# Hybrid dilated-attention and retention block with gated merge and squared-ReLU MLP

A Trainium2 kernel in Tile, and a series of changes to it. Each change is traced through the code, then its result is given.

The kernel normalises the input and projects it, runs twelve dilated attention heads and four retention heads, merges the two branches through sigmoid gates, applies `w_out`, and ends with a squared-ReLU MLP. Large products such as `pb` and `up` go through `product`, a scheme of seven half-size products N1 to N7 per unit. `split` divides an operand into a high and a low `float32r` part for TensorE. TensorE keeps program order under `manual_schedule`, and `pipe.at` and `events` place the other work between products. ScalarE and VectorE empty PSUM and split operands, while DMAs park intermediates in DRAM tensors such as `on_d`, `pa_d` and `h_d`. The framework orders each read and write by the order in which the code traces them, and pools such as `ext`, `pm2` and `core` hand out the slots.

## The inputs

The reference program's inputs, by name, type and shape:

~~~text
x: float32 [1, 1024, 1024]
norm1_g: float32 [1, 1024]
w_in: float32 [1, 1024, 12800]
q_norm_g: float32 [1, 12, 128]
k_norm_g: float32 [1, 12, 128]
ret_gn_g: float32 [1, 2048]
ret_gn_b: float32 [1, 2048]
w_proj_a: float32 [1, 512, 1024]
w_proj_b: float32 [1, 2048, 1024]
w_out: float32 [1, 1024, 1024]
norm2_g: float32 [1, 1024]
w_up: float32 [1, 1024, 4096]
w_down: float32 [1, 4096, 1024]
~~~

## The kernel

This version passes the check below. Parts that the changes do not touch are left out, as marked.

~~~python
import math
from contextlib import ExitStack
import numpy as np
import concourse.bass as bass
import concourse.tile as tile
from concourse import mybir
from concourse._compat import with_exitstack
F = mybir.dt.float32
R = mybir.dt.float32r
AF = mybir.ActivationFunctionType
OP = mybir.AluOpType
PSUM = bass.MemoryType.PSUM
DRAM = bass.MemoryType.DRAM
P = 128
S = 1024
D = 1024
NT = S // P
KT = D // P
HEADS = 12
SLOTS = 4
DH = 128
RH = 4
DK = 256
DV = 512
C = 128
NF = 16
FF = 4096
UW = 1024
EPS = 1e-6
BIG = 1e30
DIL = (1, 4, 16)
class Weights:
    WB = 6
    RAW = 3
    A, B, C, D = (0, 1), (2, 3), 5, 4
    def __init__(self, nc, rawp, wp, split):
        self.nc, self.rawp, self.wp, self.split = nc, rawp, wp, split
        self.raw, self.used, self.next = [], set(), 0
# ... lines 39 to 66 left out
        def step():
            h, l = self.buffer(buf)
            self.split(h[:, :w], l[:, :w], self.raw[r][:, :w])
            self.units[n] = h, l
            self.used.add(r)
# ... lines 72 to 81 left out
            def step():
                if isinstance(buf, tuple):
                    if not kept:
                        kept["D"] = self.buffer(buf[0])
                    h, l = (x[:, 512 * buf[1]:512 * buf[1] + 512] for x in kept["D"])
                else:
                    h, l = self.buffer(buf)
                self.split(h, l, self.raw[r][:, cols], key[0] == "up" and key[1] < 2 and key[2] != "A")
                self.units[key] = h, l
                if then:
                    then()
# ... lines 93 to 126 left out
                def step(r=r, ends=ends, buf=buf, key=key, pin=c > 0):
                    h, l = self.buffer(buf)
                    self.split(h, l, self.raw[r], pin)
                    self.units[key] = h, l
                    self.used.update(ends)
# ... lines 132 to 134 left out
    def buffer(self, b):
        if b in self.places:
            return self.places[b]
        return tuple(self.wp.tile([P, UW], R, name=f"{x}{b}", bufs=1) for x in ("wh", "wl"))
    def load(self):
# ... lines 140 to 147 left out
        raw = (self.more if b == self.RAW else self.rawp).tile([P, UW], F, name=f"raw{b}", bufs=1)
# ... lines 149 to 152 left out
    def pump(self, most=99):
        while most > 0 and self.next < len(self.steps) and self.next != self.limit:
            before, r, step = self.steps[self.next]
            if before - self.done:
                return
            while len(self.raw) <= r:
                if not self.load():
                    return
            if self.clock < self.born[r] + self.lag:
                return
            step()
            self.next += 1
            while self.load():
                pass
            most -= 1
    def take(self, count):
        lo = self.taken
        self.taken += count
        return list(range(lo, lo + count))
# ... lines 172 to 178 left out
    def free(self, *ids):
        self.done.update(ids)
        if self.pace is None:
            self.pump()
# ... lines 183 to 186 left out
class Pipe:
    def __init__(self, nc):
# ... lines 189 to 191 left out
        self.due = {}
    def at(self, lag, *fns):
        self.due.setdefault(self.slot + lag, []).extend(fns)
    def group(self, ps, terms, after=None, first=True):
        n = len(terms)
        def mm(x, y, start, stop):
            self.nc.tensor.matmul(ps, x, y, start=start, stop=stop, skip_group_check=not first)
        for i, (xh, xl, yh, yl) in enumerate(terms):
# ... lines 200 to 202 left out
            if after:
                after(i)
    def step(self, ps, terms, ends=None, first=True):
        fns = self.due.pop(self.slot, [])
        n, m = len(terms), len(fns)
        place = {}
        for j, fn in enumerate(fns):
            place.setdefault(min(n - 1, (j + 1) * n // (m + 1)), []).append(fn)
        def after(i):
            for fn in place.get(i, []):
                fn()
            if ends and i in ends:
                ends[i]()
        self.group(ps, terms, after, first)
        self.slot += 1
        self.tick()
OPERAND = {"N1": ("A", 0), "N2": ("A", 1), "N6": ("B", 0), "N3": ("B", 1), "N5": ("C", 0), "N7": ("C", 1),
           "N4": ("D", 0)}
DOWN = ("N6", "N5", "N7", "N3", "N4", "N1", "N2")
DOWN_ORDER = (("N6", False), ("N5", False), ("N1", True), ("N7", False), ("N2", True), ("N3", False), ("N4", False))
BANK = {"N1": "a", "N2": "a", "N6": "b", "N7": "b", "N4": "b", "N5": "d", "N3": "d"}
# ... lines 224 to 233 left out
def hybrid_block(ctx: ExitStack, tc: tile.TileContext, a: dict, out: bass.AP):
    nc = tc.nc
    ctx.enter_context(tc.manual_schedule(engines={mybir.EngineType.PE}))
    def pool(stack, name, bufs, side="left", **kw):
        return stack.enter_context(tc.tile_pool(name=name, bufs=bufs, side=side, reuse_waits="tile", **kw))
# ... lines 239 to 243 left out
    dram = ctx.enter_context(tc.tile_pool(name="dram", bufs=1, space=DRAM))
    mm = ctx.enter_context(tc.tile_pool(name="mm", bufs=3, space=PSUM))
    tr = ctx.enter_context(tc.tile_pool(name="tr", bufs=2, space=PSUM))
    ms = ctx.enter_context(tc.tile_pool(name="ms", bufs=3, space=PSUM))
    acc_d = dram.tile([S, HEADS, DH + 2], F, name="acc_d")
    oa_d = dram.tile([SLOTS, P, S], F, name="oa_d")
    sg_d = dram.tile([2, KT, P, S], F, name="sg_d")
    rqk_d = dram.tile([RH, 2, 2, P, S], F, name="rqk_d")
    sr_d = dram.tile([NF, P, S], F, name="sr_d")
    on_d = dram.tile([RH, 14, P, 512], F, name="on_d")
    yl_d = dram.tile([4, P, 512], F, name="yl_d")
    pa_d = dram.tile([KT, P, S], F, name="pa_d")
    pb_d = dram.tile([KT, P, S], F, name="pb_d")
    v_d = dram.tile([3, S, 512], F, name="v_d")
    qk_d = dram.tile([HEADS, P, 2, S], F, name="qk_d")
    rs_d = dram.tile([HEADS, 2, S], F, name="rs_d")
    xs_d = dram.tile([2, P, 4 * 512], F, name="xs_d")
    h_d = dram.tile([4 * (FF // 512) + 1, P, 7, 2, P], F, name="h_d")
    y_d = dram.tile([S, D], F, name="y_d")
    def slot_of(from_):
        return from_.tile([P, 4, 512], R, name="xh"), from_.tile([P, 4, 512], R, name="xl")
    XS = {(j, i): slot_of(big) for j, i in ((0, 0), (1, 0), (1, 1))}
    def X(k, ts):
        ks = k if isinstance(k, slice) else slice(k, k + 1)
        i = ts.start // 512
# ... lines 269 to 271 left out
    def bcast_row(src):
        return bass.AP(tensor=src.tensor, offset=src.offset, ap=[[0, P], [1, D]])
    def split(dst_h, dst_l, src, pin=False):
        hi = nc.scalar.activation(dst_h, src, AF.Copy)
        if pin:
            tc.keep_in_program_order(hi)
        nc.vector.tensor_tensor(dst_l, src, dst_h.bitcast(F), op=OP.subtract)
    half = const.tile([P, 2], F, name="half")
    nc.vector.memset(half, -0.5)
    ident = const.tile([P, P], F, name="ident")
    maskT = const.tile([P, RH, P], F, name="maskT")
    rc = const.tile([P, 3, RH], F, name="rc")
    gng = const.tile([P, 2, NF], F, name="gng")
    gqk = const.tile([P, 2, HEADS], F, name="gqk")
    const.tile([P, 72], F, name="rest")
    def rsqrt(dst, src, scale):
        w = src.shape[1]
        nc.vector.tensor_scalar(dst, src, scale, EPS, op0=OP.mult, op1=OP.add)
        nc.gpsimd.tensor_tensor(dst, dst, half[:, :w], op=OP.pow)
    def halves():
        return (slice(0, 512), slice(512, 1024))
    W = Weights(nc, rawp, wp, split)
# ... lines 294 to 298 left out
    NA, NG, NQ = HEADS, KT, 2 * RH
# ... lines 300 to 310 left out
    NU, RING = FF // 256, 10
    W.add_units("up", [a["w_up"][j] for j in range(NU)])
    NC = FF // 512
# ... lines 314 to 318 left out
    def product(tag, j, name, unit, operands, pu, result):
        u = unit.setdefault(j, {})
        bank = BANK[name]
        fresh = bank not in u
        if fresh:
            u[bank] = mm.tile([P, 512], F, name="mm")
        piece, half = OPERAND[name]
        wh, wl = W[tag, j, piece]
        xh, xl = operands[name]
        terms = []
        for k in range(4):
            o = 512 * half + k * P
            terms.append((wh[:, o:o + P], wl[:, o:o + P], xh[:, k, :], xl[:, k, :]))
        pipe.step(u[bank], terms, None, fresh)
        ps = u[bank]
        lo, hi = halves()
        if name == "N1":
            u["b"] = ms.tile([P, 512], F, name="ms")
            nc.scalar.activation(u["b"], ps, AF.Copy, scale=-1.0)
        elif name == "N2":
            result(j, 0, lo, ps)
        elif name == "N6":
            u["u2"] = pu().tile([P, 512], F, name="u2")
            nc.scalar.activation(u["u2"], ps, AF.Copy)
        elif name == "N7":
            u["u3"] = pu().tile([P, 512], F, name="u3")
            nc.scalar.activation(u["u3"], ps, AF.Copy)
            nc.vector.tensor_tensor(u["u3"], u["u3"], u["d"], op=OP.subtract)
            result(j, 1, hi, u["u3"])
        elif name == "N4":
            result(j, 1, lo, ps)
        elif name == "N3":
            nc.vector.tensor_tensor(u["u2"], ps, u["u2"], op=OP.subtract)
            result(j, 0, hi, u["u2"])
        if name in ("N2", "N7", "N4", "N3"):
            W.free((tag, j, piece))
    def as_rows(slot):
        return [x.rearrange("p (s a) b -> p s (a b)", s=2) for x in slot]
    def put_transposed(xn, t, q):
        pt = tr.tile([P, 4, P], F, name="tr")
# ... lines 359 to 362 left out
    def strides(g):
        return (1, 4, 8)[g]
# ... lines 365 to 370 left out
    def has_prev(g, b):
        return b > 0 if g == 0 else (b % 2 == 1 if g == 1 else False)
    def load_heads(s, i, p2b, nt=4):
        at = p2b.tile([P, nt, 3, DH + 2], F, name="at", bufs=1)
# ... lines 375 to 383 left out
    def weigh(p2b, at, st):
        nt = at.shape[1]
        w = st["w"] = p2b.tile([P, 6, nt], F, name="w")
        st["o"] = p2b.tile([P, nt, DH], F, name="oa")
# ... lines 388 to 408 left out
    def turn_mixed(s, i, p2b, st):
        nt = st["o"].shape[1]
        pt = tr.tile([P, 4, P], F, name="tr")
        for t in range(nt):
            nc.tensor.transpose(pt[:, t, :], st["o"][:, t, :], ident)
        ot = p2b.tile([P, nt * P], F, name="oaT")
# ... lines 415 to 417 left out
    def mix_next():
        if mixing:
            mixing.pop(0)()
            if len(mixing) == 1:
                pipe.at(1, mixing.pop())
# ... lines 423 to 428 left out
    g1 = cp.tile([P, D], F, name="g1")
    row = px.tile([P, D], F, name="xn", bufs=3)
    ones = cp.tile([1, P], F, name="ones")
    xts = {}
    def load_x(t):
        xts[t] = px.tile([P, D], F, name="xt", bufs=3)
        nc.sync.dma_start(xts[t], a["x"][t * P:(t + 1) * P, :])
    xts[0] = px.tile([P, D], F, name="xt", bufs=3)
# ... lines 437 to 444 left out
    ss = px.tile([P, 4], F, name="ss")
    xn = px.tile([P, D], F, name="xn", bufs=3)
    lo, hi = halves()
    gp = [mm.tile([P, 512], F, name="mm") for _ in range(2)]
# ... lines 449 to 470 left out
    def norm1(t):
        if t not in xts:
            load_x(t)
        ss = px.tile([P, 4], F, name="ss")
        xn = px.tile([P, D], F, name="xn", bufs=3)
# ... lines 476 to 479 left out
    def values(us, ts, last, from_=mm, name="mm"):
        pm = from_.tile([P, 512], F, name=name)
# ... lines 482 to 489 left out
    def differences(k):
        x = {}
        for j, i in ((0, 0), (0, 1), (1, 1), (1, 0)):
            x[j, i] = xp.tile([P, 512], F, name=f"x{j}{i}")
# ... lines 494 to 503 left out
    for n in range(3):
        us = W.take(4)
        for t in range(NT):
# ... lines 507 to 510 left out
            if n == 1 and t == 0:
                first.close()
                ES = [slot_of(pool(gst, f"ext{i}", 1, "right")) for i in range(4)]
# ... lines 514 to 524 left out
            vt = vp.tile([P, 512], F, name="vt")
# ... lines 526 to 533 left out
    def attend(n, b, bias, qk, V, acc, core):
# ... lines 535 to 540 left out
        def scores():
            sp = tr.tile([P, 4, P], F, name="tr")[:, :nk].rearrange("p a b -> p (a b)")
# ... lines 543 to 549 left out
            s = st["p"] = core.tile([P, 2 * P], F, name="s", bufs=3)
# ... lines 551 to 558 left out
        def turned(bank):
            st["t"] = core.tile([P, 2, P], F, name="pT", bufs=2)
            nc.scalar.activation(st["t"][:, :nk], bank[:, 1:1 + nk], AF.Copy)
# ... lines 562 to 571 left out
    FIRST, EACH, PAIR = 138, 9, 2
    events = {}
    def plan_core():
        core = pool(ph, "core", 1)
        cmb = pool(ph, "cmb", 1)
        tiles = {}
        def late(ins):
            tc.keep_in_program_order(ins)
        def prepare(n):
            slot, g = heads[n]
            lo = P if g == 2 else 0
            bias = core.tile([P, 2 * P - lo], F, name=f"bias{lo}", bufs=1)
            late(nc.sync.dma_start(bias, a["c_bias"][g * SLOTS + slot][:, lo:]))
            tiles.setdefault(n, [None, [], {}, {}])[0] = bias
        def bring(n, c):
            x = core.tile([P, 2, 512], F, name="qk", bufs=2)
            rb = core.tile([P, 2, 512], F, name="rb", bufs=1)
            late(nc.sync.dma_start(x, qk_d[n, :, :, 512 * c:512 * c + 512]))
            src = rs_d[n, 0, 512 * c:512 * c + 512]
            late(nc.sync.dma_start(rb, bass.AP(tensor=src.tensor, offset=src.offset, ap=[[0, P], [S, 2], [1, 512]])))
            tiles.setdefault(n, [None, [], {}, {}])[1].append(x)
            tiles[n][2][c] = x, rb
        def scale(n, c, f):
            slot, g = heads[n]
            h = g * SLOTS + slot
            x, rb = (y[:, f] for y in tiles[n][2][c])
            late(nc.vector.scalar_tensor_tensor(x, x, gqk[:, f, h:h + 1], rb, op0=OP.mult, op1=OP.mult))
        def fetch(n, b):
            slot, g = heads[n]
            V = tiles[n][3][b // 2] = core.tile([P, 2, DH], F, name="V", bufs=4)
            late(nc.sync.dma_start(V, tokens(v_d[n // 4][:, (n % 4) * DH:(n % 4) * DH + DH], g, b)))
        def on(p, fn):
            events.setdefault(p, []).append(fn)
        pairs = {}
        def begin(n, b):
            bias, qk, _, V = tiles[n]
            if b % 2 == 0:
                pairs[n] = core.tile([P, 2, DH + 2], F, name="acc", bufs=4)
            stages.append(attend(n, b, bias, qk, V, pairs[n], core))
        stages = []
        def turned(m):
            bank = tr.tile([P, 4, P], F, name="tr")
# ... lines 614 to 620 left out
        for n in range(HEADS):
            p0 = FIRST + EACH * n
            on(p0 - (4 if n % 3 else 1), lambda n=n: prepare(n))
            for c in range(2):
                if n and not c:
                    on(p0 - 5, lambda n=n: pipe.at(0, lambda: bring(n, 0)))
                else:
                    on(p0 - 4 + (3 if n else 4) * c, lambda n=n, c=c: bring(n, c))
                for f in range(2):
                    on(p0 - 1 + 4 * c, lambda n=n, c=c, f=f: scale(n, c, f))
            for b in range(NT):
                p, m = p0 + b, NT * n + b
                if b % 2 == 0:
                    on(p, lambda n=n, b=b: fetch(n, b))
                on(p, lambda n=n, b=b: begin(n, b))
                on(p, lambda m=m: pipe.at(3, lambda: turned(m)))
                on(p, lambda m=m: pipe.at(0, stages[m][0]))
        p = FIRST + EACH * HEADS - 1
        for m in (HEADS * NT, HEADS * NT + 1):
# ... lines 640 to 644 left out
                def start(s=s, i=i, held=held):
                    held["parts"] = combine(s, i, cmb, load_heads(s, i, cmb, PAIR))
# ... lines 647 to 650 left out
    with ExitStack() as ph:
# ... lines 652 to 654 left out
        pick = sq.tile([P, 63], F, name="pick", bufs=1)
# ... lines 656 to 658 left out
        def square(n, f, i, sg):
            x = sq.tile([P, 512], F, name="x", bufs=10)
# ... lines 661 to 664 left out
        def add(n):
            if not sums:
                sums["ss"] = tr.tile([P, 4, P], F, name="tr")
            to = sums["ss"].rearrange("p a b -> p (a b)")
            for m, x in squares[n]:
                nc.tensor.matmul(to[m:m + 32], pick[:, 31 - n:63 - n], x, start=n == 0, stop=n == HEADS - 1)
            if n == HEADS - 1:
                root = sq.tile([P, 512], F, name="root", bufs=1)
                y, w = (sq.tile([P, 512], F, name=x, bufs=1) for x in ("mean", "work"))
                nc.vector.tensor_scalar(y, to, 1.0 / DH, EPS, op0=OP.mult, op1=OP.add)
                nc.scalar.activation(w, y, AF.Sqrt)
                def invert(cs):
                    tc.keep_in_program_order(nc.vector.reciprocal(root[:, cs], w[:, cs]))
                def refine():
                    nc.vector.tensor_tensor(w, root, root, op=OP.mult)
                    nc.vector.tensor_tensor(w, w, y, op=OP.mult)
                    nc.vector.tensor_scalar(w, w, -0.5, 1.5, op0=OP.mult, op1=OP.add)
                    nc.vector.tensor_tensor(root, root, w, op=OP.mult)
                for c in range(4):
                    pipe.at(2 + c, lambda c=c: invert(slice(P * c, P * c + P)))
                pipe.at(6, refine)
                def hand(n):
                    r = strides(heads[n][1])
                    for f in range(2):
                        m = 64 * f + n
                        nc.sync.dma_start(rs_d[n, f].rearrange("(r j i) -> j r i", r=r, j=2),
                                          root[m:m + 33:32].rearrange("j (r i) -> j r i", r=r))
                for n in range(HEADS):
                    events.setdefault(99 + 3 * n, []).append(lambda n=n: hand(n))
        def result(j, f, cs, src):
            if j < NA:
                i = cs.start // 512
                r = strides(heads[j][1])
                sg = sgp.tile([P, 512], F, name="sg")
                nc.scalar.activation(sg.rearrange("p (r i) -> p r i", r=r), src.rearrange("p (i r) -> p r i", r=r),
                                     AF.Copy)
                to = qk_d[j, :, f].rearrange("p (r j i) -> j p r i", r=r, j=2)[i]
                src = sg.rearrange("p (r i) -> p r i", r=r)
                nc.sync.dma_start(to, src)
                square(j, f, i, sg)
                return
            n = j - NA
            sg = src
            if n < 8:
                sg = sgp.tile([P, 512], F, name="sg")
                nc.scalar.activation(sg, src, AF.Sigmoid)
                nc.vector.tensor_tensor(sg, src, sg, op=OP.mult)
                nc.sync.dma_start(sr_d[2 * n + f, :, cs], sg)
                return
            if src.space == PSUM:
                sg = sgp.tile([P, 512], F, name="sg")
                nc.scalar.activation(sg, src, AF.Copy)
            n -= 8
            nc.sync.dma_start(sg_d[f, n, :, cs] if n < NG else rqk_d[(n - NG) // 2, (n - NG) % 2, f, :, cs], sg)
        unit = {}
        NIN = NA + NG + NQ + 8
# ... lines 721 to 736 left out
    SUMS = ("N1", "N2", "N5", "N4", "N7", "N3", "N6")
    work = [(d, cs) for d in range(KT) for cs in halves()]
    def loaded(from_, src, name):
        t = from_.tile([P, 512], F, name=name)
        nc.sync.dma_start(t, src)
        return t
    def load_sum(from_, c, name, h):
        raw = from_.tile([P, 2, 512], F, name="oraw")
        o = 2 * SUMS.index(name)
        nc.sync.dma_start(raw, on_d[2 * c + h, o:o + 2].rearrange("k p t -> p k t"))
        return raw
    def sigmoid(x):
        tc.keep_in_program_order(nc.scalar.activation(x, x, AF.Sigmoid))
    def part_sum(to, raw, h):
        split(*(x[:, 2 * h:2 * h + 2] for x in to), raw, True)
    ret = ExitStack()
    with ExitStack() as ph:
        comb, load = ExitStack(), ExitStack()
        pc = pool(comb, "pc", 2)
        p2 = pool(ret, "p22", 2, "right")
        p2b = pool(ph, "p22b", 2, "right")
        ready, gates = {}, []
        def load_chunk(n):
            if n >= RH * NT:
                return
            h, c = divmod(n, NT)
            ts = slice(c * P, (c + 1) * P)
            qk = [p2.tile([P, 2, P], F, name=x, bufs=3) for x in ("rqT", "rkT")]
            for i in range(2):
                (nc.scalar if n == 1 else nc.sync).dma_start(qk[i], rqk_d[h, i, :, :, ts].rearrange("f p t -> p f t"))
            sr = p2.tile([P, 4, P], F, name="sr", bufs=4)
            nc.sync.dma_start(sr, sr_d[4 * h:4 * h + 4, :, ts].rearrange("f p t -> p f t"))
            ready[n] = (*qk, sr)
        load_chunk(0)
        load_chunk(1)
        back = [(k, i) for k in range(4) for i in range(2)]
        places = [x for i in range(2) for x in as_rows(XS[i, 0])]
        oaS = [(places[2 * p][:, i], places[2 * p + 1][:, i]) for p in range(2) for i in range(2)]
        def load_oa(s):
            raw = pr.tile([P, S], F, name="oraw")
            nc.sync.dma_start(raw, oa_d[s])
            split(*oaS[s], raw)
        for h in range(RH):
            gC = math.exp(C * math.log(1.0 - 2.0 ** (-5.0 - h)))
            us = W.take(4) if h else first
            St = p2b.tile([P, 2, DV], F, name="St", bufs=1)
            state, firsts = {}, {}
            for c in range(NT):
# ... lines 785 to 792 left out
                def decay(c=c, h=h, it=it, qT=qT, kT=kT):
                    sp = ms.tile([P, 512], F, name="ms")
                    for f in range(2):
                        nc.tensor.matmul(sp[:, :P], kT[:, f], qT[:, f], start=(f == 0), stop=(f == 1))
                    sm = p2b.tile([P, P], F, name="sm")
                    nc.vector.tensor_tensor(sm, sp[:, :P], maskT[:, h, :], op=OP.mult)
                    it["s"] = p2.tile([P, P], R, name="smh", bufs=3), p2.tile([P, P], R, name="sml", bufs=3)
                    split(*it["s"], sm)
                    if c > 0:
                        it["q"] = p2.tile([P, 2, P], R, name="qh", bufs=3), p2.tile([P, 2, P], R, name="ql", bufs=3)
                        split(*it["q"], qT)
                    if c < NT - 1:
                        pt = tr.tile([P, 4, P], F, name="tr")
                        for f in range(2):
                            nc.tensor.transpose(pt[:, f, :], kT[:, f], ident)
                        kzh = p2b.tile([P, 2, P], R, name="kzh", bufs=3)
                        kzl = p2b.tile([P, 2, P], R, name="kzl", bufs=3)
# ... lines 810 to 813 left out
                def output(c=c, h=h, it=it, state=state):
                    po = ms.tile([P, 512], F, name="ms")
# ... lines 816 to 821 left out
                    on = p2.tile([P, DV], F, name="on")
                    nc.scalar.activation(on, po, AF.Copy)
                    st = p2.tile([P, 12], F, name="st")
# ... lines 825 to 831 left out
                def update(c=c, it=it, St=St, state=state, gC=gC):
                    if c == NT - 1:
                        return
                    for f in range(2):
                        pu = ms.tile([P, 512], F, name="ms")
                        pipe.group(pu, [(it["k"][0][:, f], it["k"][1][:, f], *it["v"])])
                        if c == 0:
                            nc.vector.tensor_copy(St[:, f, :], pu)
                        else:
                            nc.vector.scalar_tensor_tensor(St[:, f, :], St[:, f, :], gC, pu, op0=OP.mult, op1=OP.add)
                    state["h"] = p2.tile([P, 2, DV], R, name="Sh", bufs=1)
                    state["l"] = p2.tile([P, 2, DV], R, name="Sl", bufs=1)
                    for f in range(2):
                        split(state["h"][:, f, :], state["l"][:, f, :], St[:, f, :])
                def put_sums(h, c, row, x):
                    cut = slice((c % 4) * P, (c % 4 + 1) * P)
                    nc.sync.dma_start(on_d[h, row:row + x.shape[1], :, cut].rearrange("f p t -> p f t"), x)
                def turn_o(c=c, h=h, it=it, sr=sr, firsts=firsts):
                    pt = tr.tile([P, 4, P], F, name="tr")
# ... lines 851 to 853 left out
                    onT = p2.tile([P, 4, P], F, name="onE" if early else "onT", bufs=5 if early else 2)
# ... lines 855 to 864 left out
                    n6 = p2.tile([P, 2, P], F, name="n6")
# ... lines 866 to 878 left out
                it["v"] = p2.tile([P, DV], R, name="vh", bufs=3), p2.tile([P, DV], R, name="vl", bufs=3)
# ... lines 880 to 886 left out
                if h < 2:
                    if c == 1:
                        at = load_heads(SLOTS - 1, h, pc)
                    if c == 3:
                        mixing = combine(SLOTS - 1, h, pc, at)
                    mix_next()
                if h == RH - 1 and c >= 4:
                    load_oa(c - 4)
                if h == RH - 1 and 3 <= c < NT - 1:
                    d, cs = work[c - 3]
                    gates.append(loaded(pm2, sg_d[0, d, :, cs], "s0"))
                if h == RH - 1 and c == NT - 1:
                    W.lag, W.pace = 2, 1
                    raws = [(name, g, load_sum(pr, 0, name, g), -3) for name, g in (("N5", 0), ("N5", 1), ("N7", 0))]
    with ExitStack() as ph:
        ES, e1, exts = None, ExitStack(), ExitStack()
        OPB = [{"N5": XS[0, 1], "N7": XS[1, 1]}, {}]
        waiting = [("N7", 1)] + [(name, h) for name in ("N1", "N2", "N4", "N6") for h in range(2)]
        spare = []
        sigmoid(gates[0])
        for n, (d, cs) in enumerate(work):
            if not cs.start:
                ua, = W.take(1)
                uh, ul = W[ua]
            if len(gates) == n + 3 and n + 3 < len(work):
                e, es = work[n + 3]
                gates.append(loaded(pm2, sg_d[0, e, :, es], "s0"))
            for _ in range(2 if len(gates) < n + 8 else 0):
                if spare:
                    e, es = work[len(gates)]
                    gates.append(spare.pop(0))
                    nc.sync.dma_start(gates[-1], sg_d[0, e, :, es])
            pp = ms.tile([P, 512], F, name="ms")
            pipe.step(pp, [(uh[:, k * P:(k + 1) * P], ul[:, k * P:(k + 1) * P], oaS[k][0][:, cs], oaS[k][1][:, cs])
                           for k in range(SLOTS)], {SLOTS - 1: lambda: W.free(ua)} if cs.start else None)
            if n < len(work) - 1:
                s0 = gates[n + 1]
                if s0 in places:
                    gates[n + 1] = pm2.tile([P, 512], F, name="s0")
                tc.keep_in_program_order(nc.scalar.activation(gates[n + 1], s0, AF.Sigmoid))
            nc.vector.tensor_tensor(gates[n], gates[n], pp, op=OP.mult)
            nc.sync.dma_start(pa_d[d, :, cs], gates[n])
            if ES is None and not pipe.due:
                ret.close()
                more = pool(body, "more", 1, "right")
                W.more = more
                ext = pool(exts, "ext", 3, "right")
                ES = [slot_of(ext) for _ in range(3)] + [slot_of(pool(e1, "ext1", 1, "right"))]
                places = [x[:, k].bitcast(F) for x in ES[3] for k in range(4)]
                spare = list(places)
                OPB[0].update({"N1": ES[0], "N2": ES[1], "N6": ES[3], "N4": ES[2], "N3": XS[0, 0]})
                OPB[1].update({"N1": XS[1, 0], "N2": ES[0], "N6": ES[1], "N5": ES[3], "N7": XS[0, 1],
                               "N4": XS[1, 1], "N3": ES[2]})
            if raws and raws[0][0] in OPB[0] and raws[0][3] <= n - 2:
                name, h, raw, _ = raws.pop(0)
                part_sum(OPB[0][name], raw, h)
            if waiting and waiting[0][0] in OPB[0] and (n % 2 or n > 11) and len(raws) < 3:
                name, h = waiting.pop(0)
                raws.append((name, h, load_sum(pr, 0, name, h), n))
        for name, h, raw, _ in raws:
            part_sum(OPB[0][name], raw, h)
        assert not waiting
        load.close()
        YS = [XS[0, 0], XS[1, 0], ES[0], ES[1]]
        pub = pool(ph, "pub", 1)
        class parts:
            @staticmethod
            def tile(shape, dtype, name):
                return pub.tile(shape, dtype, name=name, bufs=2 if name == "u2" else 1)
        pm3 = pool(ph, "pm3", 10)
        order = [(0, "N1"), (1, "N1"), (0, "N2"), (1, "N2")]
        for j in range(6):
            order += [(j, "N6"), (j + 2, "N1"), (j, "N5"), (j, "N7"), (j + 2, "N2"), (j, "N4"), (j, "N3")]
        order += [(6, "N6"), (6, "N5"), (6, "N7"), (7, "N6"), (6, "N4"), (7, "N5"), (7, "N7"), (6, "N3"), (7, "N4"),
                  (7, "N3")]
        results = [(j, *{"N2": (0, 0), "N7": (1, 1), "N4": (1, 0), "N3": (0, 1)}[name])
                   for j, name in order if name in ("N2", "N7", "N4", "N3")]
        ahead, late = {}, {}
        def fetch(n):
            if n >= len(results):
                return
            j, f, i = results[n]
            d, cs = 2 * (j % 4) + f, halves()[i]
            if j < 4 and f:
                return
            srcs = [sg_d[1], pa_d] if j < 4 else [sg_d[1], pb_d] + [pa_d] * f
            ahead[n] = [loaded(pm3, src[d, :, cs], "s") for src in srcs]
        def keep(j, f, cs, y):
            yh, yl = (x[:, f, cs] for x in as_rows(YS[j - 4]))
            split(yh, yl, y)
        def result(j, f, cs, src):
            n = results.index((j, f, cs.start // 512))
            fetch(n + 2)
            if n + 1 in ahead:
                sigmoid(ahead[n + 1][0])
            if n not in ahead:
                y = src
                if src.space == PSUM:
                    y = pm3.tile([P, 512], F, name="s")
                    nc.scalar.activation(y, src, AF.Copy)
                nc.sync.dma_start(pb_d[2 * j + f, :, cs], y)
                return
            sgb, y, *pa = ahead.pop(n)
            if pa:
                nc.vector.tensor_tensor(y, y, src, op=OP.add)
                nc.vector.tensor_tensor(y, y, sgb, op=OP.mult)
                nc.vector.tensor_tensor(y, y, pa[0], op=OP.add)
            else:
                nc.vector.tensor_tensor(sgb, sgb, src, op=OP.mult)
                nc.vector.tensor_tensor(y, y, sgb, op=OP.add)
            if j < 4:
                nc.sync.dma_start(pb_d[2 * j + f, :, cs], y)
            elif f or cs.start:
                keep(j, f, cs, y)
            else:
                nc.sync.dma_start(yl_d[j - 4], y)
        after = {(3, "N1"): "N2", (3, "N2"): "N6", (3, "N6"): "N5", (3, "N5"): "N7", (3, "N7"): "N4", (3, "N4"): "N3"}
        free = {(3, "N3"): 4, (7, "N1"): 5, (7, "N2"): 6, (7, "N6"): 7}
        fetched = {order[order.index(at) - 3]: u for at, u in free.items()}
        todo, unit = [(c, name, k) for c, name in ((0, "N3"),) for k in range(4)], {}
        begun = []
        def load_part(c, name, k):
            return loaded(pm3, on_d[2 * c + k // 2, 2 * SUMS.index(name) + k % 2], "s")
        fetch(0)
        fetch(1)
        sigmoid(ahead[0][0])
        for i, (j, name) in enumerate(order):
            product("pb", j, name, unit, OPB[j // 4], lambda: parts, result)
            todo += [(1, after[j, name], k) for k in range(4) if (j, name) in after]
            if (j, name) == (1, "N6"):
                todo += [(1, "N1", k) for k in range(4)]
            while begun and begun[0][0] <= i - 3:
                _, c, op, k, raw = begun.pop(0)
                split(*(x[:, k] for x in OPB[c][op]), raw)
            while todo and len(begun) < 6 and (len(begun) < 2 or begun[-2][0] < i):
                begun.append((i, *todo[0], load_part(*todo.pop(0))))
            if (j, name) in free:
                u = free[j, name]
                lo, _ = halves()
                keep(u, 0, lo, late.pop(u))
            if (j, name) in fetched:
# ... lines 1028 to 1035 left out
    with ExitStack() as ph:
        cp = pool(norm2, "cp5", 1)
        pn = pool(norm2, "pn5", 2)
        g2 = cp.tile([P, D], F, name="g2")
        nc.sync.dma_start(g2, bcast_row(a["norm2_g"]))
        ssq = cp.tile([P, NT, 4], F, name="ssq")
        kept = {}
        def put(dst, cut, src):
            split(*(x[:, :, cut] for x in dst), src)
        def turn_xn(xn, t, q):
            pt = tr.tile([P, 4, P], F, name="tr")
# ... lines 1047 to 1050 left out
            if t < 4:
                x = kept[q, t] = pn.tile([P, 4, P], F, name=f"x{q}")
                nc.scalar.activation(x, pt, AF.Copy)
                put(OP7["N2" if q else "N1"], cut, x)
                return
            x0, x1 = kept[0, t - 4], kept[1, t - 4]
            if q == 0:
                x2 = kept[2] = pn.tile([P, 4, P], F, name="x2", bufs=2)
                nc.scalar.activation(x2, pt, AF.Copy)
                nc.vector.tensor_tensor(x0, x0, pt, op=OP.subtract)
                return
            x2, x3 = kept[2], x0
            if t >= 6:
                x6, x7 = (pn.tile([P, 4, P], F, name=x) for x in ("x6", "x7"))
                nc.scalar.activation(x7, pt, AF.Copy)
                nc.vector.tensor_tensor(x6, x3, x7, op=OP.add)
                put(OP7["N6"], cut, x6)
                put(OP7["N5"], cut, x3)
                def rest():
                    tc.keep_in_program_order(nc.vector.tensor_tensor(x2, x2, x7, op=OP.subtract))
                    put(OP7["N7"], cut, x2)
                    nc.vector.tensor_tensor(x1, x1, x6, op=OP.subtract)
                    put(OP7["N4"], cut, x1)
                    put(OP7["N3"], cut, x7)
                pipe.at(3 if t == 6 else 1, rest)
                return
            put(OP7["N3"], cut, pt)
            nc.vector.tensor_tensor(x2, x2, pt, op=OP.subtract)
            nc.vector.tensor_tensor(pt, x3, pt, op=OP.add)
            put(OP7["N6"], cut, pt)
            put(OP7["N5"], cut, x3)
            put(OP7["N7"], cut, x2)
            nc.vector.tensor_tensor(x1, x1, pt, op=OP.subtract)
            put(OP7["N4"], cut, x1)
        W.limit = W.first["up"] + 3
        order = [(0, t) for t in range(NT)] + [(1, t) for t in (0, 4, 1, 5, 2, 3, 6, 7)]
        ahead = []
        def load_rows(n):
            nb, t = order[n]
            ts = slice(t * P, (t + 1) * P)
            xt = pn.tile([P, 512], F, name="xr")
            nc.sync.dma_start(xt, a["x"][ts, halves()[nb]])
            y0 = None
            if nb == 1:
                y0 = pn.tile([P, 512], F, name="y0")
                nc.sync.dma_start(y0, y_d[ts, :512])
            ahead.append((xt, y0))
        load_rows(0)
        for nb in range(2):
            us = W.take(4)
            ns = halves()[nb]
            for n, t in enumerate([t for b, t in order if b == nb]):
# ... lines 1103 to 1106 left out
                pm = mm.tile([P, 512], F, name="mm")
# ... lines 1108 to 1119 left out
                if nb == 1:
                    nc.vector.tensor_tensor(ssq[:, t, 2:3], ssq[:, t, 0:1], ssq[:, t, 1:2], op=OP.add)
                    rsqrt(ssq[:, t, 3:4], ssq[:, t, 2:3], 1.0 / D)
                    xn = pn.tile([P, D], F, name="xn2")
# ... lines 1124 to 1130 left out
    with ExitStack() as ph:
        up_pool, early, sumst, row_parts = None, [], ExitStack(), []
        unit = {}
        def temps():
            nonlocal up_pool
            if up_pool is None:
# ... lines 1137 to 1139 left out
                Y.update((r, y0.tile([P, D], F, name=f"Y{r}")) for r in (0, 4))
                first = pool(sumst, "rn", 1)
                row_parts.extend(tuple(first.tile([P, 2 * P], R, name=f"r{x}{i}") for x in "hl") for i in range(4))
                up_pool = pool(ph, "p26", 2)
            return up_pool
        def result(j, f, cs, src):
            if pipe.slot <= last_turn:
                early.append((j, f, cs, src))
                return
            while early:
                result(*early.pop(0))
            q = "u3" if f and cs.start else "u2" if cs.start else ("q11", "q12")[f]
            r = src if src.space != PSUM else temps().tile([P, 512], F, name=q, bufs=2 if f else 3)
            nc.scalar.activation(r, src, AF.Relu)
            nc.scalar.activation(r, r, AF.Square)
            held[j, q] = r
            if q != "u2":
                put_operand(j, {"q11": "N1", "q12": "N2", "u3": "N4"}[q], r)
            if q == "u2":
                for name, x, y in (("N5", "u3", "u2"), ("N7", "u2", "q11"), ("N6", "q11", "N5"), ("N3", "q12", "N6")):
                    tail.append((j, name, x, y))
                    if j < NU - 1:
                        add_tail()
        held, tail = {}, []
        def add_tail():
            j, name, x, y = tail.pop(0)
            held[j, name] = temps().tile([P, 512], F, name="s", bufs=4)
# ... lines 1167 to 1177 left out
        Y = {}
        def flat(name):
            return [x.rearrange("p a b -> p (a b)") for x in OP7[name]]
# ... lines 1181 to 1187 left out
        def load_rows(b):
            if b == 0:
                for o, name in enumerate(DOWN):
                    if name in first_raw:
                        nc.sync.dma_start(first_raw[name], h_d[b, :, o].rearrange("p k q -> p (k q)"))
            elif b <= len(units):
                n = 5 if b == len(units) else 7
                nc.sync.dma_start(raws[(b - 1) % 3][:, :n * 2 * P], h_d[b, :, :n].rearrange("p o k q -> p (o k q)"))
        def part_rows(upto):
            while turns["parted"] < min(upto, len(stream)):
                i = turns["parted"]
                u, name = stream[i]
                b = u + (name not in ("N1", "N2"))
                o = DOWN.index(name)
                src = raws[(b - 1) % 3][:, o * 2 * P:(o + 1) * 2 * P] if b else first_raw[name]
                h, l = row_parts[i % RING]
                nc.scalar.activation(h, src, AF.Copy)
                nc.gpsimd.tensor_tensor(l, src, h.bitcast(F), op=OP.subtract)
                rows[u, name] = [x.rearrange("p (k q) -> p k q", k=2) for x in (h, l)]
                turns["parted"] += 1
                if name == "N4":
                    load_rows(b + 3)
        def down(u, name):
# ... lines 1211 to 1217 left out
            if fresh:
                b[bank] = mm.tile([P, 512], F, name="mm")
# ... lines 1220 to 1225 left out
            if name == "N1":
                b["b"] = ms.tile([P, 512], F, name="ms")
# ... lines 1228 to 1238 left out
            if t == 3:
                W.free(("dn", c, name))
        def weight_places(name, slot):
            for i, part in enumerate("ab"):
                W.places[name + part] = [x[:, 1024 * i:1024 * i + 1024] for x in flat(slot)]
            W.free(("place", name))
        order = strassen_order(NU)
        order.remove((2, "N1"))
        order.insert(order.index((0, "N6")), (2, "N1"))
        for j, name in order:
            if (j, name) in ((1, "N2"), (0, "N5")):
                W.limit = W.limit + 1 if j else len(W.steps) - 11 * (NC - 1)
                W.pump()
                if not j:
                    W.lag, W.pace = 2, 1
            product("up", j, name, unit, OP7, temps, result)
            if j < NU - 1:
                continue
# ... lines 1257 to 1259 left out
            if name == "N2":
                part_rows(4)
                weight_places("n2", name)
            if name == "N5":
                row_parts.extend(tuple(x[:, 2 * P * i:2 * P * (i + 1)] for x in flat(name)) for i in range(6))
                part_rows(9)
            if name == "N7":
                down(0, "N1")
            if name == "N4":
# ... lines 1269 to 1273 left out
        Y.update((r, y1.tile([P, D], F, name=f"Y{r}")) for r in (1, 5))
        raws.append(y1.tile([P, 7 * 2 * P], F, name="r2"))
        W.places["y1a"] = [y1.tile([P, UW], R, name=f"y1a{x}") for x in "hl"]
        Y.update((r, y1.tile([P, D], F, name=f"Y{r}")) for r in (3, 7, 2, 6))
# ... lines 1278 to 1286 left out
    with ExitStack() as ph:
        w1 = pool(ph, "w1", 1)
        for x in "abc":
            W.places["w1" + x] = [w1.tile([P, UW], R, name=f"w1{x}{i}") for i in "hl"]
        W.free(("place", "w1"))
        px = pool(ph, "px7", 2)
        for u in range(1, len(units)):
# ... lines 1294 to 1297 left out
            if 2 <= c < 6 and t % 2 == 0:
                r = 2 * (c - 2) + t // 2
                xr = px.tile([P, D], F, name="xr")
# ... lines 1301 to 1313 left out
def _down_quarters(w):
    c = w.shape[0] // 512
    q = w.reshape(c, 2, 2, P, 2, 512).transpose(0, 2, 4, 3, 1, 5).reshape(c, 2, 2, P, 1024)
    return np.ascontiguousarray(np.stack([q[:, 0, 0], q[:, 1, 0], q[:, 1, 1], q[:, 0, 1]], 1))
# ... lines 1318 to 1341 left out
def _layout(x, norm1_g, w_in, q_norm_g, k_norm_g, ret_gn_g, ret_gn_b, w_proj_a, w_proj_b, w_out, norm2_g, w_up,
            w_down):
    w = np.asarray(w_in)[0]
    A, Q, K, V, G = 0, 4608, 5632, 6656, 8704
    GA, GB = 10752, 11776
    def r(lo, n):
        return np.arange(lo, lo + n)
    gates = [np.concatenate([r(GA + d * P, P), r(GB + d * P, P)]) for d in range(KT)]
# ... lines 1350 to 1373 left out
def kernel(**inputs):
# ... lines 1375 to 1378 left out
    for name, v in _layout(**inputs).items():
        arrays[f"in_{name}"] = v
        aps[name] = nc.dram_tensor(f"in_{name}", v.shape, mybir.dt.from_np(v.dtype), kind="ExternalInput").ap()
    out = nc.dram_tensor("out_0", (S, D), F, kind="ExternalOutput").ap()
# ... lines 1383 to 1387 left out
~~~

## The check

Each version is built for the chip and then run in the instruction-level simulator with its race detector on. The run must end, and the outputs must be finite and agree with the reference within bounds. A version can fail by a data race (a PSUM bank conflict among them), a semaphore race, a deadlock, NaN or inf, wrong values, a read of memory that it has not written, or a refusal by the build. The simulator fills memory that was never written with NaN and refuses most reads of bytes that still belong to an earlier tile. Tile gives a tile its slot at its first write; tiles of one tag take their slots in the order in which the code first writes them, while other ready work may be reordered; a deadlock over slots is found when the kernel is built.

## Change 1, to the kernel above

This one passes the check and is taken as given; a later change starts from it.

~~~diff
--- before.py
+++ after.py
@@ -622,10 +622,7 @@
             p0 = FIRST + EACH * n
             on(p0 - (4 if n % 3 else 1), lambda n=n: prepare(n))
             for c in range(2):
-                if n and not c:
-                    on(p0 - 5, lambda n=n: pipe.at(0, lambda: bring(n, 0)))
-                else:
-                    on(p0 - 4 + (3 if n else 4) * c, lambda n=n, c=c: bring(n, c))
+                on(p0 - 4 + (3 if n else 4) * c, lambda n=n, c=c: bring(n, c))
                 for f in range(2):
                     on(p0 - 1 + 4 * c, lambda n=n, c=c, f=f: scale(n, c, f))
             for b in range(NT):
@@ -755,7 +752,7 @@
         pc = pool(comb, "pc", 2)
         p2 = pool(ret, "p22", 2, "right")
         p2b = pool(ph, "p22b", 2, "right")
-        ready, gates = {}, []
+        ready = {}
         def load_chunk(n):
             if n >= RH * NT:
                 return
@@ -892,11 +889,9 @@
                     mix_next()
                 if h == RH - 1 and c >= 4:
                     load_oa(c - 4)
-                if h == RH - 1 and 3 <= c < NT - 1:
-                    d, cs = work[c - 3]
-                    gates.append(loaded(pm2, sg_d[0, d, :, cs], "s0"))
                 if h == RH - 1 and c == NT - 1:
                     W.lag, W.pace = 2, 1
+                    gates = [loaded(pm2, sg_d[0, d, :, cs], "s0") for d, cs in work[:3]]
                     raws = [(name, g, load_sum(pr, 0, name, g), -3) for name, g in (("N5", 0), ("N5", 1), ("N7", 0))]
     with ExitStack() as ph:
         ES, e1, exts = None, ExitStack(), ExitStack()
@@ -1249,16 +1244,14 @@
             if (j, name) in ((1, "N2"), (0, "N5")):
                 W.limit = W.limit + 1 if j else len(W.steps) - 11 * (NC - 1)
                 W.pump()
-                if not j:
-                    W.lag, W.pace = 2, 1
             product("up", j, name, unit, OP7, temps, result)
             if j < NU - 1:
                 continue
             if name == "N1":
                 for b in range(3):
                     load_rows(b)
+                part_rows(4)
             if name == "N2":
-                part_rows(4)
                 weight_places("n2", name)
             if name == "N5":
                 row_parts.extend(tuple(x[:, 2 * P * i:2 * P * (i + 1)] for x in flat(name)) for i in range(6))
~~~

## Change 2, to the kernel above

~~~diff
--- before.py
+++ after.py
@@ -901,29 +901,26 @@
     with ExitStack() as ph:
         ES, e1, exts = None, ExitStack(), ExitStack()
         OPB = [{"N5": XS[0, 1], "N7": XS[1, 1]}, {}]
-        waiting = [("N7", 1)] + [(name, h) for name in ("N1", "N2", "N4", "N6") for h in range(2)]
-        spare = []
+        waiting = [("N7", 1)] + [(name, h) for name in ("N1", "N2", "N6", "N4") for h in range(2)]
+        spare, extra, gx = None, 0, ExitStack()
         sigmoid(gates[0])
         for n, (d, cs) in enumerate(work):
             if not cs.start:
                 ua, = W.take(1)
                 uh, ul = W[ua]
-            if len(gates) == n + 3 and n + 3 < len(work):
+            if len(gates) == n + 3 and n + 3 < len(work) and (spare is None or extra == 8):
                 e, es = work[n + 3]
                 gates.append(loaded(pm2, sg_d[0, e, :, es], "s0"))
             for _ in range(2 if len(gates) < n + 8 else 0):
-                if spare:
+                if spare and len(gates) < len(work):
                     e, es = work[len(gates)]
-                    gates.append(spare.pop(0))
-                    nc.sync.dma_start(gates[-1], sg_d[0, e, :, es])
+                    gates.append(loaded(spare, sg_d[0, e, :, es], "s1"))
+                    extra += 1
             pp = ms.tile([P, 512], F, name="ms")
             pipe.step(pp, [(uh[:, k * P:(k + 1) * P], ul[:, k * P:(k + 1) * P], oaS[k][0][:, cs], oaS[k][1][:, cs])
                            for k in range(SLOTS)], {SLOTS - 1: lambda: W.free(ua)} if cs.start else None)
             if n < len(work) - 1:
-                s0 = gates[n + 1]
-                if s0 in places:
-                    gates[n + 1] = pm2.tile([P, 512], F, name="s0")
-                tc.keep_in_program_order(nc.scalar.activation(gates[n + 1], s0, AF.Sigmoid))
+                sigmoid(gates[n + 1])
             nc.vector.tensor_tensor(gates[n], gates[n], pp, op=OP.mult)
             nc.sync.dma_start(pa_d[d, :, cs], gates[n])
             if ES is None and not pipe.due:
@@ -931,29 +928,25 @@
                 more = pool(body, "more", 1, "right")
                 W.more = more
                 ext = pool(exts, "ext", 3, "right")
-                ES = [slot_of(ext) for _ in range(3)] + [slot_of(pool(e1, "ext1", 1, "right"))]
-                places = [x[:, k].bitcast(F) for x in ES[3] for k in range(4)]
-                spare = list(places)
-                OPB[0].update({"N1": ES[0], "N2": ES[1], "N6": ES[3], "N4": ES[2], "N3": XS[0, 0]})
-                OPB[1].update({"N1": XS[1, 0], "N2": ES[0], "N6": ES[1], "N5": ES[3], "N7": XS[0, 1],
-                               "N4": XS[1, 1], "N3": ES[2]})
+                ES = [slot_of(ext) for _ in range(3)]
+                spare = pool(gx, "gates", 8, "right")
+                OPB[0].update({"N1": ES[0], "N2": ES[1], "N6": ES[2], "N3": XS[0, 0]})
+                OPB[1].update({"N1": XS[1, 0], "N2": ES[0], "N6": ES[1], "N5": ES[2], "N7": XS[0, 1],
+                               "N4": XS[1, 1]})
             if raws and raws[0][0] in OPB[0] and raws[0][3] <= n - 2:
                 name, h, raw, _ = raws.pop(0)
                 part_sum(OPB[0][name], raw, h)
-            if waiting and waiting[0][0] in OPB[0] and (n % 2 or n > 11) and len(raws) < 3:
+            if waiting and waiting[0][0] in (*OPB[0], "N4") and (n % 2 or n > 11) and len(raws) < 3:
                 name, h = waiting.pop(0)
                 raws.append((name, h, load_sum(pr, 0, name, h), n))
-        for name, h, raw, _ in raws:
-            part_sum(OPB[0][name], raw, h)
         assert not waiting
-        load.close()
         YS = [XS[0, 0], XS[1, 0], ES[0], ES[1]]
-        pub = pool(ph, "pub", 1)
-        class parts:
-            @staticmethod
-            def tile(shape, dtype, name):
-                return pub.tile(shape, dtype, name=name, bufs=2 if name == "u2" else 1)
-        pm3 = pool(ph, "pm3", 10)
+        def parts():
+            class pick:
+                @staticmethod
+                def tile(shape, dtype, name):
+                    return pub.tile(shape, dtype, name=name, bufs=2 if name == "u2" else 1)
+            return pick
         order = [(0, "N1"), (1, "N1"), (0, "N2"), (1, "N2")]
         for j in range(6):
             order += [(j, "N6"), (j + 2, "N1"), (j, "N5"), (j, "N7"), (j + 2, "N2"), (j, "N4"), (j, "N3")]
@@ -1007,11 +1000,22 @@
         begun = []
         def load_part(c, name, k):
             return loaded(pm3, on_d[2 * c + k // 2, 2 * SUMS.index(name) + k % 2], "s")
-        fetch(0)
-        fetch(1)
-        sigmoid(ahead[0][0])
         for i, (j, name) in enumerate(order):
-            product("pb", j, name, unit, OPB[j // 4], lambda: parts, result)
+            if i == 2:
+                gx.close()
+                ES.append(slot_of(pool(e1, "ext1", 1, "right")))
+                OPB[0]["N4"] = OPB[1]["N3"] = ES[3]
+                for op, h, raw, _ in raws:
+                    part_sum(OPB[0][op], raw, h)
+                load.close()
+                pub = pool(ph, "pub", 1)
+                pm3 = pool(ph, "pm3", 10)
+                fetch(0)
+                fetch(1)
+                sigmoid(ahead[0][0])
+            product("pb", j, name, unit, OPB[j // 4], parts, result)
+            if i < 2:
+                continue
             todo += [(1, after[j, name], k) for k in range(4) if (j, name) in after]
             if (j, name) == (1, "N6"):
                 todo += [(1, "N1", k) for k in range(4)]
~~~

The change loads later gates into an eight-slot `gates` pool, then closes it and opens `ext1` at the third product, reassigning `ES[2]` and `ES[3]` and deferring the N4 sums. Two things are to be checked: whether `ES[3]` is written only after every gate in that region has been consumed, and whether each `OPB` operand is split before its product and kept until its last one.

The `gates` pool has eight [P, 512] fp32 tiles, 8 × 2 KiB = 16 KiB per partition, and the two [P, 4, 512] tiles of `slot_of` also take 16 KiB. All sixteen trips over `work` trace their multiply into `gates[n]` and their store to `pa_d` before the product loop starts. `gx.close()` comes at `i == 2`, and the first write of `ES[3]` is the `part_sum` below it, which waits under `reuse_waits="tile"` for those tiles. Every gate is consumed first.

`raws` is a queue of at most three, and N4 is last in `waiting`. After the loop it holds only both N4 halves, and these are split at `i == 2`. Products 0 and 1 read N1; (0, "N6") is index 4 and (0, "N4") is index 9.

For the second half, `after` refills `ES[2]` with N5 after (3, "N6") and `ES[3]` with N3 after (3, "N4"). The pairs N1/N2, N2/N6, N5/N7 and N7/N4 likewise share `ES[0]`, `ES[1]`, `XS[0, 1]` and `XS[1, 1]`. The last sums, N3, are split at indices 34 and 35, before (4, "N3") at 38.

Verdict: it passes the check.

Result: the version passed the check.

## Change 3, on top of change 2

~~~diff
--- before.py
+++ after.py
@@ -931,8 +931,8 @@
                 ES = [slot_of(ext) for _ in range(3)]
                 spare = pool(gx, "gates", 8, "right")
                 OPB[0].update({"N1": ES[0], "N2": ES[1], "N6": ES[2], "N3": XS[0, 0]})
-                OPB[1].update({"N1": XS[1, 0], "N2": ES[0], "N6": ES[1], "N5": ES[2], "N7": XS[0, 1],
-                               "N4": XS[1, 1]})
+                OPB[1].update({"N1": XS[1, 0], "N2": ES[0], "N6": ES[1], "N7": XS[0, 1],
+                               "N4": XS[1, 1], "N3": ES[2]})
             if raws and raws[0][0] in OPB[0] and raws[0][3] <= n - 2:
                 name, h, raw, _ = raws.pop(0)
                 part_sum(OPB[0][name], raw, h)
@@ -1004,7 +1004,7 @@
             if i == 2:
                 gx.close()
                 ES.append(slot_of(pool(e1, "ext1", 1, "right")))
-                OPB[0]["N4"] = OPB[1]["N3"] = ES[3]
+                OPB[0]["N4"] = OPB[1]["N5"] = ES[3]
                 for op, h, raw, _ in raws:
                     part_sum(OPB[0][op], raw, h)
                 load.close()
~~~

The change swaps two operand places, so that `OPB[1]["N3"]` uses `ES[2]` and `OPB[1]["N5"]` shares `ES[3]` with `OPB[0]["N4"]`. Two things are to be checked: whether the splits into `OPB[1]["N5"]` come after (3, "N4") has read `OPB[0]["N4"]`, and whether those into `OPB[1]["N3"]` come after (3, "N6") has read `OPB[0]["N6"]`.

In `order` the block of unit 3 begins at index 4 + 21 = 25 with (3, "N6"), and (3, "N4") is index 30. `after` appends four (1, "N5", k) entries at 25. The earlier entries were begun by index 16, so `todo` is empty then. Two loads begin per index: k = 0, 1 at 25 and k = 2, 3 at 26. An entry begun at `i - 3` is split after the product of index `i`, so the N5 splits are traced at 28 and 29.

`OPB[1]["N5"]` is now `ES[3]`, which still holds `OPB[0]["N4"]`. Both high and low parts are overwritten before product 30. The framework follows the traced order, so (3, "N4") waits for these splits and multiplies the second half's N5 sums by its own weights. Everything it reads has been written, so nothing is refused.

The N3 entries are appended at index 30 and split at 34 and 35, after (3, "N6") read `ES[2]` at 25, so that place holds. The wrong product goes through `result(j, 1, lo, ps)` into `pb_d[7, :, 0:512]`, which unit 7 adds to its sum.

Verdict: it gives wrong values.

Result: the version gave wrong values.

~~~text
output 0 (1, 1024, 1024): relative error 3.240e-01 (under 2e-2 is asked for); farthest at (0, 23, 601): -226.3479461669922 for 170.17703247070312
~~~

## Change 4, on top of change 1

~~~diff
--- before.py
+++ after.py
@@ -890,35 +890,26 @@
                 if h == RH - 1 and c >= 4:
                     load_oa(c - 4)
                 if h == RH - 1 and c == NT - 1:
-                    W.lag, W.pace = 2, 1
                     gates = [loaded(pm2, sg_d[0, d, :, cs], "s0") for d, cs in work[:3]]
                     raws = [(name, g, load_sum(pr, 0, name, g), -3) for name, g in (("N5", 0), ("N5", 1), ("N7", 0))]
     with ExitStack() as ph:
         ES, e1, exts = None, ExitStack(), ExitStack()
         OPB = [{"N5": XS[0, 1], "N7": XS[1, 1]}, {}]
-        waiting = [("N7", 1)] + [(name, h) for name in ("N1", "N2", "N4", "N6") for h in range(2)]
-        spare = []
+        waiting = [("N7", 1)] + [(name, h) for name in ("N1", "N2", "N6") for h in range(2)]
+        W.lag, W.pace = 2, 1
         sigmoid(gates[0])
         for n, (d, cs) in enumerate(work):
             if not cs.start:
                 ua, = W.take(1)
                 uh, ul = W[ua]
-            if len(gates) == n + 3 and n + 3 < len(work):
-                e, es = work[n + 3]
+            if len(gates) < len(work):
+                e, es = work[len(gates)]
                 gates.append(loaded(pm2, sg_d[0, e, :, es], "s0"))
-            for _ in range(2 if len(gates) < n + 8 else 0):
-                if spare:
-                    e, es = work[len(gates)]
-                    gates.append(spare.pop(0))
-                    nc.sync.dma_start(gates[-1], sg_d[0, e, :, es])
             pp = ms.tile([P, 512], F, name="ms")
             pipe.step(pp, [(uh[:, k * P:(k + 1) * P], ul[:, k * P:(k + 1) * P], oaS[k][0][:, cs], oaS[k][1][:, cs])
                            for k in range(SLOTS)], {SLOTS - 1: lambda: W.free(ua)} if cs.start else None)
             if n < len(work) - 1:
-                s0 = gates[n + 1]
-                if s0 in places:
-                    gates[n + 1] = pm2.tile([P, 512], F, name="s0")
-                tc.keep_in_program_order(nc.scalar.activation(gates[n + 1], s0, AF.Sigmoid))
+                sigmoid(gates[n + 1])
             nc.vector.tensor_tensor(gates[n], gates[n], pp, op=OP.mult)
             nc.sync.dma_start(pa_d[d, :, cs], gates[n])
             if ES is None and not pipe.due:
~~~

The change loads every gate through `pm2` without the `spare` places, removes N4 from `waiting`, and sets `W.lag, W.pace` at the start of the next phase. Two things are to be checked: whether each `s0` load gets a `pm2` slot without waiting on work ordered behind it, and whether `OPB[0]["N4"]` in `ES[2]` holds its sums before (0, "N4") reads it.

`gates` starts with three entries, and each trip adds one until all sixteen are loaded, so trip n loads `work[n + 3]` while gates n to n + 2 are still live. Gate n - 1 had its last use, the store to `pa_d`, in the trip before. That is four `s0` tiles at a time, as in the first trip of the version it starts from. Each load waits only on work traced ahead of it, and the first place holds.

`OPB[0]["N4"]` is `ES[2]`, a pair `xh`, `xl` from `ext`. Apart from N3, which `todo` brings, the first-half sums come from `raws`, which begins with N5 twice and N7, and from `waiting`, which now lists N7, N1, N2 and N6. N4 is in neither, so `part_sum` never fills `ES[2]`. Its other user in `OPB`, `OPB[1]["N3"]`, is queued only after (3, "N4").

`ext` is opened on the right just after `ret.close()`, in space where `p2` kept tiles such as `vh` and `vl`. The products at indices 0 to 8 read filled places. Index 9, (0, "N4"), hands `ES[2]` to TensorE while its bytes still belong to those earlier tiles. A chip would multiply the stale contents.

Verdict: it reads memory that it has not written, or goes out of bounds.

Result: the version read memory that it had not written, or went out of bounds.

~~~text
RuntimeError: Attempt to read data for sbuf tensor xh_11490 (id: 1694) accessed memory that's potentially conflicting with
  - vl_11125 (line 876, id: 1630)
  - vh_11242 (line 876, id: 1652)
~~~
